# A change to a kernel

A Trainium2 kernel in raw Bass. Each change is traced through the code before it is run; then its result is given, and at the end why.

## The inputs

From the reference program:

~~~python
D_MODEL = 2048
BATCH = 1
SEQ = 256
DEPTH = 1
S5_WIDTH = D_MODEL // 2
S5_GROUP = 16
S5_GROUPS = S5_WIDTH // S5_GROUP
S5_STATE = 64
S5_DT_MIN = 0.001
S5_DT_MAX = 0.1
DN_HEADS = 8
DN_DK = 128
DN_DV = 128
DN_QK_WIDTH = DN_HEADS * DN_DK
DN_V_WIDTH = DN_HEADS * DN_DV
DN_CONV = 4
DN_CHUNK = 64
DN_DT_MIN = 0.001
DN_DT_MAX = 0.1
FFN_DIM = 5632
FFN_CONV = 3
NORM_EPS = 1e-6
OFF_U = S5_WIDTH
OFF_QKV = OFF_U + 2 * DN_QK_WIDTH + DN_V_WIDTH
OFF_Z = OFF_QKV + DN_V_WIDTH
OFF_BETA = OFF_Z + DN_HEADS
OFF_ALPHA = OFF_BETA + DN_HEADS
OFF_GS = OFF_ALPHA + D_MODEL
N_IN = OFF_GS + D_MODEL
SPLITS = [OFF_U, OFF_QKV, OFF_Z, OFF_BETA, OFF_ALPHA, OFF_GS]
GRID_W = 64
CTX_LEN = 256
D_MIX = D_MODEL
D_ATTN = D_MIX // 2
D_RWKV = D_MIX - D_ATTN
HEAD_DIM = 64
N_HEADS_A = D_ATTN // HEAD_DIM
N_KV_HEADS = 4
GQA_GROUP = N_HEADS_A // N_KV_HEADS
WINDOW = 128
BLOCK = 128
BAND = BLOCK + 2 * WINDOW
ROPE_BASE = 10000.0
RWKV_HEAD = 64
N_HEADS_R = D_RWKV // RWKV_HEAD
def setup_inputs(seed=0):
    out = dict(first_inputs(seed))
    for name, value in second_inputs(seed + 1).items():
        if name != "x":
            out[name + "_2"] = value
    return out
def setup_inputs(seed=0):
    import zlib
    import numpy as np
    out = dict(_drawn_inputs(seed))
    spreads = {}
    factors = {'mix_norm_w': 4.271,
     's5_log_dt': 38.352,
     's5_a_re': 64.0,
     's5_a_im': 38.128,
     's5_b_re': 52.584,
     's5_b_im': 54.912,
     's5_c_re': 53.32,
     's5_c_im': 53.736,
     'dn_norm_w': 8.0,
     'ffn_norm_w': 3.855,
     'final_norm_w': 2.742,
     'ada_b_2': 2.781,
     'norm1_g_2': 5.249,
     'norm2_g_2': 26.113,
     'attn_sink_2': 8.0,
     'w_up_2': 13.557,
     'k_k_2': 200.0,
     'k_a_2': 5.173,
     'lnx_g_2': 172.43,
     'lnx_b_2': 200.0,
     'w0_2': 3.664}
    for name, (base, spread) in spreads.items():
        noise = np.random.default_rng([zlib.crc32(name.encode()), seed]).standard_normal(out[name].shape)
        drawn = base * np.exp(spread * noise) if base else spread * noise
        out[name] = jnp.asarray(drawn.astype(out[name].dtype))
    for name, factor in factors.items():
        out[name] = (out[name] * factor).astype(out[name].dtype)
    return out
~~~

## The kernel

This version passes the check below. Parts that the changes do not touch are left out, as marked.

~~~python
import concourse.bass as bass
from concourse import mybir
from contextlib import ExitStack
import numpy as np
F32 = mybir.dt.float32
F32R = mybir.dt.float32r
U32 = mybir.dt.uint32
ALU = mybir.AluOpType
ACT = mybir.ActivationFunctionType
AX = mybir.AxisListType
ds = bass.ds
P = 128
T = 256
# ... lines 14 to 20 left out
C = 64
NCH = T // C
PIECE = 8
PW = PIECE * P
# ... lines 25 to 32 left out
        self.sem, self.names, self.k = sem, names, 0
    def did(self, name):
        assert self.names[self.k % len(self.names)] == name, (self.names[self.k % len(self.names)], name)
        self.k += 1
        return self.sem
    def at(self, i, name):
        return self.sem, i * len(self.names) + (self.names.index(name) + 1)
    def before(self, i, bodies=1):
# ... lines 41 to 43 left out
ROUND0, _r = {}, 0
for _n, _c in PHASES:
    ROUND0[_n] = _r
# ... lines 47 to 65 left out
def program(nc, d):
    ctx = ExitStack()
    with ctx:
        base = (nc.sbuf_base + 63) // 64 * 64
        def sb(name, shape, offset, dt=F32):
            return nc.alloc_sbuf_tensor_at(name, [P] + list(shape), dt, offset=base + int(offset * KB))
        def sem(name):
            return ctx.enter_context(nc.semaphore(name))
# ... lines 74 to 76 left out
        raw = sb("raw", [4, 2 * PW], 16)
# ... lines 78 to 91 left out
        H0, A0, TMP = 87.75, 119.75, 191.75
# ... lines 93 to 159 left out
        po = [ctx.enter_context(nc.psum_tensor(f"po{n}", [P, 512], F32)) for n in range(4)]
# ... lines 161 to 164 left out
        landed = [sem(f"landed{n}") for n in range(4)]
        hi_ready, lo_ready, used = sem("hi_ready"), sem("lo_ready"), sem("used")
# ... lines 167 to 178 left out
        sa = steps("split_act", "hi0 hi1 hi2 hi3")
# ... lines 180 to 185 left out
        def load_round(sp, src, rnd, n, first=False, chunks=range(4), ring=4):
            for c in chunks:
# ... lines 188 to 190 left out
                sp.dma_start(raw[:, c % ring, :], src(n, c)).then_inc(landed[c], 16)
        def split_hi(act, rnd, k, width=PW, ring=4):
            if k >= 8:
                rnd, k = rnd + 1, k - 8
            if k % 2 == 0:
                act.wait_ge(landed[k // 2], rnd * 16 + 16)
            act.wait_ge(used, rnd * 8 + k - 3)
            act.activation(w_hi[:, k % 4, 0:width], raw[:, k // 2 % ring, (k % 2) * PW:(k % 2) * PW + width],
                           ACT.Copy).then_inc(hi_ready, 1)
        def split_lo(dve, rnd, k, width=PW, ring=4):
# ... lines 201 to 203 left out
            dve.tensor_tensor(w_lo[:, k % 4, 0:width], raw[:, k // 2 % ring, (k % 2) * PW:(k % 2) * PW + width],
                              w_hi[:, k % 4, 0:width].bitcast(F32), ALU.subtract).then_inc(lo_ready, 1)
        def products(pe, rnd, k, tiles, bank, act_hi, act_lo, first, last, turn=None, split=None):
# ... lines 207 to 209 left out
            for n, (s, t) in enumerate(tiles):
# ... lines 211 to 219 left out
        def project(pe, phase, rounds, act_hi, act_lo, k_tiles, r_off=0, t_off=0, split=None):
            per = 8 if k_tiles == 8 else 4
            with pe.Fori(0, rounds) as i:
                rnd = i + (ROUND0[phase] + r_off)
                for k in range(8):
                    o = k if k_tiles == 8 else k // 2
                    half = 0 if k_tiles == 8 else k % 2
                    turn = None
                    if half == 0:
                        turn = i * (per // 4) + (TURN0[phase] + t_off + o // 4)
                    products(pe, rnd, k, [(s, half * 8 + s) for s in range(8)], o % 4, act_hi, act_lo,
                             half == 0, half == 1 or k_tiles == 8, turn, split if k < 2 else None).then_inc(used, 1)
        def project_down(pe, phase, first=0, last=4):
            with pe.Fori(first, last) as i:
                for q in range(24):
                    rnd, k, o, s = i * 3 + (ROUND0[phase] + q // 8), q % 8, q // 6, q % 6
                    tiles = [(t, s * 8 + t) for t in range(8 if s < 5 else 4)]
                    products(pe, rnd, k, tiles, o, f_hi, f_lo, s == 0, s == 5,
                             i + TURN0[phase] if s == 0 else None).then_inc(used, 1)
        def down_width(q):
            return PW // 2 if q % 6 == 5 else PW
# ... lines 241 to 247 left out
        def sum_act(act, phase, i, o, p):
            act.wait_ge(*freed(phase, i, 4, o))
            act.wait_ge(tile_sum, i * 4 + (17 * p + 1 + o))
            settle(act)
# ... lines 252 to 276 left out
        def split_quarter_act(act, q, out_hi, n, shift=None, h=hf):
            act.wait_ge(*nb_v.at(n, HQ[q]))
            if shift is None:
                last = act.activation(out_hi[:, 4 * q:4 * q + 4, :], h[:, 4 * q:4 * q + 4, :], ACT.Copy)
# ... lines 281 to 283 left out
            last.then_inc(sa.did(f"hi{q}"), 1)
        def split_quarter_dve(dve, m, q, out_lo, out_hi, shift=None, h=hf):
            s = slice(4 * q, 4 * q + 4)
            dve.wait_ge(*sa.at(m, f"hi{q}"))
            if shift is None:
                last = dve.tensor_tensor(out_lo[:, s, :], h[:, s, :], out_hi[:, s, :].bitcast(F32), ALU.subtract)
            else:
                for t in range(4 * q, 4 * q + 4):
                    last = dve.scalar_tensor_tensor(out_lo[:, t, :], h[:, t, :], shift(t),
                                                    out_hi[:, t, :].bitcast(F32), ALU.add, ALU.subtract)
# ... lines 294 to 300 left out
        def split_act(act, m, out_hi, n, shift=None):
            for q in range(4):
                act.wait_ge(*nv.at(n, ("h0", "h1", "h2", "h")[q]))
                if shift is None:
                    act.activation(out_hi[:, 4 * q:4 * q + 4, :], hf[:, 4 * q:4 * q + 4, :], ACT.Copy)\
                       .then_inc(sa.did(f"hi{q}"), 1)
                else:
                    for t in range(4 * q, 4 * q + 4):
                        last = act.activation(out_hi[:, t, :], hf[:, t, :], ACT.Identity, bias=shift(t))
                    last.then_inc(sa.did(f"hi{q}"), 1)
        def freed(phase, i, per, o, r_off=0):
            return free[o % 4], i * (per // 4) + (TURN0[phase] + r_off + o // 4 + 1)
        def all_freed(eng, phase):
            for n in range(4):
                eng.wait_ge(free[n], TURN0[phase])
        def settle(eng):
            eng.sem_inc(settled, 1)
        def quarters(bank):
            return bank[:].rearrange("p (m s) -> p m s", m=4)
        def b4(n):
            return quarters(pa[n])
        ADA_S5, ADA_DN, ADA_ATT = 10, 6, 8
        ada_landed = [sem("ada_landed0"), sem("ada_landed1")]
        ada_used, ada_copied, ada_cols, ada_read = sem("ada_used"), sem("ada_copied"), sem("ada_cols"), sem("ada_read")
        cv_in, ada_zero, ada_sel_set = sem("cv_in"), sem("ada_zero"), sem("ada_sel_set")
        cva = steps("cva", "silu")
        q_names = " ".join
        s5_in, s5_ct_in = [sem("s5_in0"), sem("s5_in1")], [sem("s5_ct_in0"), sem("s5_ct_in1")]
        io_in, mask_in = sem("io_in"), sem("mask_in")
        s5ca = steps("s5_coef_act", "dt mag sin half")
        s5cv = steps("s5_coef_dve", "p1 p2 done")
        s5t, s5r = steps("s5_turns", "f2"), steps("s5_whole", "f0 f1")
        s5c = steps("s5_scaled", "c0 c1")
        s5g = steps("s5_trig", "sp sn hs sq cos")
        s5v = steps("s5_v", "c2 c3 v0 v1 v2 zr zi x0 x1 x2")
        s5_bu, s5_read, s5_sum, s5_gelu = sem("s5_bu"), sem("s5_read"), sem("s5_sum"), sem("s5_gelu")
        gate_done = sem("gate_done")
        una, unp = steps("unit_act", q_names([f"sq{p}" for p in range(8)] + ["sqrt"])), \
            steps("unit_pe", q_names([f"sum{p}" for p in range(8)] + [f"bc{p}" for p in range(8)]))
        unv = steps("unit_dve", q_names(["zero one hot s0 s1 eps rec"] + [f"mul{p}" for p in range(8)]))
# ... lines 341 to 343 left out
        dna = steps("dn_a", q_names(["e1 bv"] + [f"vn{c}" for c in range(NCH)] + ["sq o"]))
        dnv = steps("dn_v", q_names(["df kb el qg kg kd em at aqm aq init"]
                                    + [f"ur{c} st{c}" for c in range(NCH)] + ["var"]))
        dnp = steps("dn_p", q_names(["eg be gc kt kk kq vt"] + [f"ks{c} vn{c} o{c} st{c}" for c in range(NCH)] + ["sum"]))
        dn_wide = sem("dn_wide")
        dnta, dntv = steps("dn_tail_a", "sqrt"), steps("dn_tail_v", "rec o1 o2")
        inv = [(sem(f"inv_pe{a}"), sem(f"inv_dve{a}"), tuple(v[:, 2 * a:2 * a + 2, :] for v in (i_a, i_t, i_tt, i_p)),
                pa[2 * a:2 * a + 2], "tt") for a in range(2)]
        branch_done = sem("branch_done")
        glu_v = steps("glu_v", "out")
        mrg_v, mrg_a, mrg_lo = steps("mrg_v", "sum"), sem("mrg_hi"), sem("mrg_lo")
        branch_lo, ones_set = sem("branch_lo"), sem("ones_set")
        conv_sum = sem("conv_sum")
        CONV0 = 72
        ff_silu, ff_prod, ff_hi, ff_lo = sem("ff_silu"), sem("ff_prod"), sem("ff_hi"), sem("ff_lo")
        def bc4(ap):
            return ap.broadcast_to([P, 4, P])
        def ada_load(sp, m):
            if m >= 2:
                sp.wait_ge(ada_used, m - 1)
            sp.dma_start(raw[:, 2 + m % 2, :], d["ada"][m:m + 1].rearrange("a p w -> p (a w)"))\
              .then_inc(ada_landed[m % 2], 16)
        def ada_chunk(pe, m, bank):
            c = m % 4
            pe.wait_ge(ada_landed[m % 2], (m // 2 + 1) * 16)
            w = raw[:, 2 + m % 2, :]
            for t in range(4):
                mm = pe.matmul(bank[32 * t:32 * t + 2, :], cve[:, 4 * c + t, :], w[:, t * 512:t * 512 + 512],
                               start=c == 0, stop=c == 3)
            mm.then_inc(ada_used, 1)
        def ada_columns(pe, b, row, out):
            pe.wait_ge(ada_copied, b + 1)
            for s in range(4):
                mm = pe.matmul(out[:, 2 * s:2 * s + 2], row[:, s * P:s * P + P], ada_sel[:], start=True, stop=True)
            mm.then_inc(ada_cols, 1)
        def ada_act(act, b, row, bank):
            act.wait_ge(ada_used, b * 4 + 4)
            if b:
                act.wait_ge(ada_cols, b)
            act.activation(row[:], bank[:], ACT.Copy).then_inc(ada_copied, 1)
# ... lines 384 to 394 left out
        def pieces(pe, phase, rounds, r_off, act_hi, act_lo, k_tiles, bank, guard):
            per = 8 if k_tiles == 8 else 4
            for i in range(rounds):
                rnd = ROUND0[phase] + r_off + i
                for k in range(8):
                    o = k if k_tiles == 8 else k // 2
                    half = 0 if k_tiles == 8 else k % 2
                    if half == 0:
                        guard(pe, i * per + o)
                    pe.wait_ge(lo_ready, rnd * 8 + k + 1)
                    for s in range(8):
                        t = half * 8 + s
                        hi, lo = (w[:, k % 4, s * P:s * P + P] for w in (w_hi, w_lo))
                        first, end = half == 0 and s == 0, (k_tiles == 8 or half == 1) and s == 7
# ... lines 409 to 413 left out
                    mm.then_inc(used, 1)
# ... lines 415 to 424 left out
        def s5_coef_act(act):
            act.activation(s_w[:, 0, :], pcol("log_dt", 0, 32), ACT.Exp).then_inc(s5ca.did("dt"), 1)
            for _ in range(3):
# ... lines 428 to 432 left out
            act.activation(s_w[:, 7, :], s_w[:, 3, :], ACT.Sin, scale=0.5).then_inc(s5ca.did("half"), 1)
            yield
        def s5_coef_dve(dve, link):
# ... lines 436 to 441 left out
            link(dve.tensor_scalar(w(4), w(4), MAGIC, None, ALU.subtract))
# ... lines 443 to 447 left out
            dve.wait_ge(*s5ca.at(0, "half"))
# ... lines 449 to 451 left out
            link(dve.tensor_scalar(w(8), w(8), 1.0, None, ALU.subtract))
# ... lines 453 to 465 left out
            link(dve.tensor_tensor(w(6), w(6), w(7), ALU.subtract))
# ... lines 467 to 470 left out
        ADA_AT = [[] for _ in range(S5_N)]
        ADA_END = [(b + 1) * S5_N // ADA_S5 - 1 for b in range(ADA_S5)]
        for _b in range(ADA_S5):
            _first = _b * S5_N // ADA_S5
# ... lines 475 to 489 left out
        def gate_out(act, n):
            act.wait_ge(used, (ROUND0["w_in"] + 10) * 8 + 2 * n + 2)
            act.activation(gates[:, n, :], gate_bank(n), ACT.Copy).then_inc(free[n % 4], 1)
        def gate_sigmoid(act, i):
            act.wait_ge(free[3], TURN0["w_in"] + 10 + i + 1)
            s = slice(4 * i, 4 * i + 4)
            act.activation(gates[:, s, :], gates[:, s, :], ACT.Sigmoid).then_inc(gate_done, 1)
        def s5_act(act):
            def turns(n):
# ... lines 499 to 501 left out
                act.activation(s_fr[:, n % 2, :], s_io[:], ACT.Copy, scale=th, bias=MAGIC).then_inc(s5r.did("f0"), 1)
                act.wait_ge(*s5r.at(n, "f0"))
                act.activation(s_fr[:, n % 2, :], s_fr[:, n % 2, :], ACT.Copy, bias=-MAGIC).then_inc(s5r.did("f1"), 1)
# ... lines 505 to 525 left out
            def cosine(n):
# ... lines 527 to 529 left out
                act.activation(s_cos[:, n % 2, :], s_hs[:], ACT.Copy, scale=-2.0, bias=1.0).then_inc(s5g.did("cos"), 1)
# ... lines 531 to 566 left out
        def s5_dve(dve):
# ... lines 568 to 572 left out
            def readout_weights(n):
# ... lines 574 to 579 left out
                dve.scalar_tensor_tensor(s_cp[:, 0, q, 32 * q:32 * q + 32], re, cr, s_c1[:, b, 0, :],
                                         ALU.mult, ALU.subtract).then_inc(s5v.did("c2"), 1)
                dve.scalar_tensor_tensor(s_cp[:, 1, q, 32 * q:32 * q + 32], re, nci, s_c1[:, b, 1, :],
                                         ALU.mult, ALU.subtract).then_inc(s5v.did("c3"), 1)
            turns(0)
            for n in range(S5_N):
# ... lines 586 to 616 left out
                dve.tensor_tensor(s_x[:, b, :, :], s_x[:, b, :, :], s_p[:], ALU.subtract).then_inc(s5v.did("x2"), 1)
# ... lines 618 to 869 left out
        def narrow(bank, first=0):
# ... lines 871 to 945 left out
        def dn_act(act, i):
# ... lines 947 to 965 left out
            for c in range(NCH):
                _, r = tok(c)
# ... lines 968 to 1028 left out
            dve.tensor_tensor(i_a[:], b4(0), i_a[:], ALU.mult).then_inc(dnv.did("at"), 1)
# ... lines 1030 to 1203 left out
        j_inv = {x: pair(f"j_inv_{x}", [4, C], A0 + 20 + 2 * n, 1) for n, x in enumerate("cl")}
        j_p, j_work = pair("j_p", [4, C], 76, 1), pair("j_work", [4, C], 78, 1)
        k_ah, k_g = pair("k_ah", [4, T], A0 + 24, 4), pair("k_g", [4, T], R2, 4)
        k_vt = sb("k_vt", [8, P], R2 + 8)
        k_rh = pair("k_rh", [2, T], R2 + 12, 2)
        k_bk = pair("k_bk", [2, 8, P], RAW, 8)
        k_nv = pair("k_nv", [4, 2, P], 16, 4)
        k_ab, k_ak = pair("k_ab", [2, 4, C], 24, 2), pair("k_ak", [2, 4, C], 60, 2)
# ... lines 1212 to 1223 left out
        k_u = [sb("k_u0", [P], R3 + 7.25), sb("k_u1", [P], R4 + 9)]
        k_S, k_ur = pair("k_S", [P], 84.5, 0.5), pair("k_ur", [P], 85.5, 0.5)
        o_hi = sb("o_hi", [KD, T], A0, F32R)
        o_lo = sb("o_lo", [KD, T], A0 + 16, F32R)
        def order(e):
            return range(NCH) if e == 0 else range(NCH - 1, -1, -1)
# ... lines 1230 to 1250 left out
        pre_a = {x: steps(f"pre_a_{x}", "vs s0 s1 a0 t0 a1 t1 pk vt gi0 g0 bk0 gi1 g1 bk1 nv0 nv1") for x in "cl"}
        pre_v = {x: steps(f"pre_v_{x}", " ".join(f"cs{e} kd{e} b0{e} b1{e} kh{e} an{e} ah{e}" for e in range(2))
# ... lines 1253 to 1256 left out
        ch_a = {x: steps(f"ch_a_{x}", by_chunk([], lambda s, end, zero: ([] if zero or end else ["sg{e}_{s}"])
                         + ["u{e}_{s}"], x)) for x in "cl"}
        ch_v = {x: steps(f"ch_v_{x}", " ".join(
# ... lines 1260 to 1268 left out
        X, I, inv_bank = (pa[2], po[2]), (pa[0], po[0], pa[1], po[1]), (pa[3], po[3])
# ... lines 1270 to 1554 left out
        def half(a):
            return slice(64 * a, 64 * a + 64)
        def off(x):
            return 0 if x == "c" else T
        def rk_pool(pool):
            def load(j, n, landed):
                pool.dma_start(k_w[:, n:n + 2], d["rk_w"][ds(j, 1), :, n:n + 2, :].rearrange("a p n c -> p (a n) c"))\
                    .then_inc(landed, 16)
# ... lines 1563 to 1594 left out
        def slot(x, q):
            return 2 * q + (x == "l")
# ... lines 1597 to 1600 left out
        def two(bank, first=0):
# ... lines 1602 to 1604 left out
        def prep_pe(pe, j, x, q):
            A, V, Q = pre_a[x], pre_v[x], pre_p[x]
            H, U = cols_of(x), slot(x, q)
            pe.wait_ge(k_up_in, j * 16 + 16)
            if x == "l":
                pe.wait_ge(*pre_v["c"].at(j, "kk"))
            elif not first_unit(j, x):
                pe.wait_ge(*pre_v["l"].at(j - 1, "kk"))
            settle(pe)
            for n, name in enumerate("sa"):
                for e in range(2):
                    pe.matmul(I[e][:, n * T:n * T + T], k_w[half(e), n, :], zl[half(e), n, H], start=True, stop=True)\
                      .then_inc(Q.did(f"{name}{e}"), 1)
            yield
            pe.wait_ge(*A.at(j, "vs"))
# ... lines 1620 to 1624 left out
            mm.then_inc(Q.did("vt"), 1)
            yield
            for e in range(2):
                pe.wait_ge(*V.at(j, f"kh{e}"))
                if e:
                    pe.wait_ge(*A.at(j, "vt"))
# ... lines 1631 to 1636 left out
                mm.then_inc(Q.did(f"bk{e}"), 1)
# ... lines 1638 to 1654 left out
            pe.wait_ge(*V.at(j, "ah1"))
            pe.wait_ge(*A.at(j, "a1"))
            heads(0, I[0:2], (k_bh[0], k_ah[1]), (k_ah[0], k_bh[1]))[1].then_inc(Q.did("hd0"), 1)
            pe.wait_ge(*A.at(j, "bk1"))
            heads(0, I[2:4], k_kh, k_ah)[1].then_inc(Q.did("hd1"), 1)
            yield
            pe.wait_ge(*Q.at(j, "hd0"))
            for e, mm in enumerate(heads(1, I[0:2], (k_bh[0], k_ah[1]), (k_ah[0], k_bh[1]))):
                mm.then_inc(Q.did(f"im{e}"), 1)
            pe.wait_ge(*Q.at(j, "hd1"))
            for e, mm in enumerate(heads(1, I[2:4], k_kh, k_ah)):
                mm.then_inc(Q.did(f"nt{e}"), 1)
            yield
            pe.wait_ge(*V.at(j, "nt1"))
# ... lines 1669 to 1678 left out
            for e in range(2):
                mm[e].then_inc(Q.did(f"nv{e}"), 1)
            if x == "l":
                pe.wait_ge(*V.at(j, "rh1"))
                heads(0, I[0:2], k_bh, k_rh)[1].then_inc(Q.did("bh"), 1)
                pe.wait_ge(*Q.at(j, "bh"))
                for e, mm in enumerate(heads(1, I[0:2], k_bh, k_rh)):
                    mm.then_inc(Q.did(f"ab{e}"), 1)
            yield
            if x == "l":
                pe.wait_ge(*V.at(j, "ab1"))
                heads(0, I[0:2], k_kh, k_rh)[1].then_inc(Q.did("kh"), 1)
                pe.wait_ge(*Q.at(j, "kh"))
                for e, mm in enumerate(heads(1, I[0:2], k_kh, k_rh)):
                    mm.then_inc(Q.did(f"ak{e}"), 1)
            pe.wait_ge(*A.at(j, "nv0"))
            pe.wait_ge(*A.at(j, "pk"))
            pe.matmul(I[2][:, 0:T], k_pick[0:32], k_rows[0:32], start=True, stop=True).then_inc(Q.did("sum"), 1)
            if x == "l":
                pe.wait_ge(*V.at(j, "bo2"))
                pe.wait_ge(*A.at(j, "nv1"))
                pe.matmul(I[3][:, 0:T], k_bd[:], k_bo[:], start=True, stop=True).then_inc(Q.did("bonus"), 1)
            yield
            yield
        def norm_pick(act, row):
            return act.activation(k_pick[0:32].rearrange("p (a c) -> p a c", a=2),
                                  ident[0:32, ds(row, 2)].unsqueeze(2).broadcast_to([32, 2, 64]), ACT.Copy)
        def prep_act(act, j, x, q):
            A, V, Q = pre_a[x], pre_v[x], pre_p[x]
            U = slot(x, q)
            B = slice(2 * U, 2 * U + 2)
            act.activation(k_vs[:], zv[:, ds(j, 1), cols_of(x)].rearrange("p a t -> p (a t)"), ACT.Copy)\
               .then_inc(A.did("vs"), 1)
            for n, (out, col) in enumerate(((k_s, "w0"), (k_a, "a0"))):
                for e in range(2):
                    act.wait_ge(*Q.at(j, f"a{e}"))
                    settle(act)
                    act.activation(out[e][:], I[e][:, n * T:n * T + T], ACT.Sigmoid,
                                   bias=par[:, ds(j + (COL[col] + 8 * e), 1)]).then_inc(A.did(f"{'sa'[n]}{e}"), 1)
                    if n:
                        act.wait_ge(*A.at(j, f"a{e}"))
                        settle(act)
                        act.activation(k_kd[e][:], k_a[e][:], ACT.Identity, bias=k_oka[:, ds(j, 1)],
                                       scale=par[:, ds(j + COL["k_a"], 1)]).then_inc(A.did(f"t{e}"), 1)
            norm_pick(act, j * 2 + (16 if x == "c" else 2)).then_inc(A.did("pk"), 1)
            yield
            act.wait_ge(*Q.at(j, "vt"))
            act.activation(k_vt[:, B], two(I[2]), ACT.Copy).then_inc(A.did("vt"), 1)
            for e in range(2):
                act.wait_ge(*V.at(j, f"cs{e}"))
                act.activation(k_gi[e][:], k_cs[e][:], ACT.Exp, scale=DECAY).then_inc(A.did(f"gi{e}"), 1)
                act.activation(k_g[e][:, U], k_cs[e][:], ACT.Exp, scale=-DECAY).then_inc(A.did(f"g{e}"), 1)
                yield
                act.wait_ge(*Q.at(j, f"bk{e}"))
                act.activation(k_bk[e][:, :, B], I[3 - e][:].rearrange("p (m n c) -> p m n c", m=2, n=2), ACT.Copy)\
                   .then_inc(A.did(f"bk{e}"), 1)
# ... lines 1735 to 1737 left out
            for e in range(2):
                act.wait_ge(*Q.at(j, f"nv{e}"))
                act.activation(k_nv[e][:, U], two(I[2 + e]), ACT.Copy).then_inc(A.did(f"nv{e}"), 1)
            yield
            yield
        def prep_dve(dve, j, x, q):
            A, V, Q = pre_a[x], pre_v[x], pre_p[x]
            H, U = cols_of(x), slot(x, q)
            def then(ins, name):
                ins.then_inc(V.did(name), 1)
                dve.wait_ge(*V.at(j, name))
            def signal(ins, name):
                ins.then_inc(V.did(name), 1)
# ... lines 1751 to 1754 left out
            zr_j = tile(zr, slice(0, T))
            yield
            for e in range(2):
                dve.wait_ge(*A.at(j, f"s{e}"))
                s, b = (k_s[e][:], k_cs[e][:]) if e == 0 else (k_s[e][:, ::-1], k_cs[e][:, ::-1])
                signal(dve.tensor_tensor_scan(b, k_rst[:], s, 0.0, ALU.mult, ALU.add), f"cs{e}")
                dve.wait_ge(*A.at(j, f"t{e}"))
                then(dve.tensor_tensor(k_kd[e][:], k_kd[e][:], tile(zk), ALU.mult), f"kd{e}")
                then(dve.tensor_tensor(k_bh[e][:], k_kk[:, H], k_a[e][:], ALU.mult), f"b0{e}")
                dve.wait_ge(*A.at(j, f"gi{e}"))
                signal(dve.tensor_tensor(k_bh[e][:], k_bh[e][:], k_gi[e][:], ALU.mult), f"b1{e}")
                signal(dve.tensor_tensor(k_kh[e][:], k_kd[e][:], k_gi[e][:], ALU.mult), f"kh{e}")
                dve.wait_ge(*A.at(j, f"g{e}"))
                ah, kk, g = (v.rearrange("p (c s) -> p c s", c=NCH) for v in (k_ah[e][:, U], k_kk[:, H], k_g[e][:, U]))
                now, ago = (slice(1, C), slice(0, C - 1)) if e == 0 else (slice(0, C - 1), slice(1, C))
                edge = slice(0, 1) if e == 0 else slice(C - 1, C)
# ... lines 1771 to 1773 left out
            if x == "l":
                for e in range(2):
                    dve.wait_ge(*A.at(j, f"g{e}"))
                    signal(dve.tensor_tensor(k_rh[e][:, q], zr_j, k_g[e][:, U], ALU.mult), f"rh{e}")
# ... lines 1778 to 1787 left out
            dve.wait_ge(*A.at(j, "g1"))
            for e in range(2):
                dve.wait_ge(*Q.at(j, f"im{e}"))
                signal(dve.tensor_tensor(j_a[x][e][:], narrow(I[e]), all4(6), ALU.mult), f"im{e}")
            for e in range(2):
                m = 6 + 2 * e
                dve.wait_ge(*Q.at(j, f"nt{e}"))
                signal(dve.tensor_tensor(k_nt[e][:], narrow(I[2 + e]), all4(m), ALU.mult), f"nt{e}")
            yield
            if x == "l":
                for e in range(2):
                    m = 7 + 2 * e
                    dve.wait_ge(*Q.at(j, f"ab{e}"))
                    signal(dve.tensor_tensor(k_ab[e][:, q], narrow(I[e]), all4(m), ALU.mult), f"ab{e}")
            yield
            if x == "l":
                for e in range(2):
                    m = 7 + 2 * e
                    dve.wait_ge(*Q.at(j, f"ak{e}"))
                    signal(dve.tensor_tensor(k_ak[e][:, q], narrow(I[e]), all4(m), ALU.mult), f"ak{e}")
            dve.wait_ge(*Q.at(j, "sum"))
            signal(dve.scalar_tensor_tensor(k_kk[:, other], raw_k, kk_col, I[2][:, 0:T], ALU.mult, ALU.mult), "kk")
            if x == "l":
                dve.wait_ge(*Q.at(j, "bonus"))
# ... lines 1812 to 1814 left out
        def inverse_pe(pe, j, x):
            yield
            pe.wait_ge(j_done[1][1], inv_no(j, x) * 17 + 3)
            settle(pe)
            for l in range(1, 6):
                inv_mask_pe(pe, inv_no(j, x), jinv[x], l)
                yield
                inv_sum_pe(pe, inv_no(j, x), jinv[x], l)
                yield
        def inverse_act(act, j, x):
            yield
        def inverse_dve(dve, j, x):
            dve.wait_ge(*pre_v[x].at(j, "im1"))
            inv_first_dve(dve, inv_no(j, x), jinv[x])
            yield
            for l in range(1, 6):
                inv_mask_dve(dve, inv_no(j, x), jinv[x], l)
                yield
                inv_sum_dve(dve, inv_no(j, x), jinv[x], l)
                yield
        def chunk_pe(pe, j, x, q):
            A, V, Q = ch_a[x], ch_v[x], ch_p[x]
            U = slot(x, q)
            for s in range(NCH):
                zero, end = x == "c" and s == 0, x == "l" and s == NCH - 1
                if s == 0:
                    for e in range(2):
                        pe.wait_ge(j_done[e][1], inv_no(j, x) * 17 + 17)
                    if x == "l":
                        pe.wait_ge(*ch_v["c"].at(j, f"sb1_{NCH - 1}"))
                    elif not isinstance(j, int) or j > 0:
                        pe.wait_ge(*po_v.at(j - 1, "y1"))
                if not zero:
                    for e in range(2):
                        c = order(e)[s]
                        if s:
                            pe.wait_ge(*V.at(j, f"sa{e}_0" if x == "c" and s == 1 else f"sb{e}_{s - 1}"))
                        pe.matmul(X[e][half(c % 2), P:2 * P], k_ah[e][:, U, c * C:c * C + C], k_S[e][:],
                                  start=True, stop=True).then_inc(Q.did(f"ks{e}_{s}"), 1)
                yield
                for e in range(2):
                    c = order(e)[s]
                    r, n = half(c % 2), c // 2
                    if zero:
                        pe.wait_ge(*pre_a[x].at(j, f"nv{e}"))
                    else:
                        pe.wait_ge(*V.at(j, f"ur{e}_{s}"))
                    settle(pe)
                    for a in range(2):
                        rhs = k_nv[e][r, U, n, half(a)] if zero else k_ur[e][r, half(a)]
                        mm = pe.matmul(X[e][r, P + 64 * a:P + 64 * a + 64], j_inv[x][e][r, 2 * a + n, :], rhs,
                                       start=True, stop=True)
                    mm.then_inc(Q.did(f"u{e}_{s}"), 1)
                yield
                for e in range(2):
                    c = order(e)[s]
                    r, n = half(c % 2), c // 2
                    blk = 2 * U + n
                    pe.wait_ge(*A.at(j, f"u{e}_{s}"))
                    if not end:
                        settle(pe)
                        for m, w in enumerate((k_u[e][r], k_vt[r, blk, :])):
                            for a in range(2):
                                mm = pe.matmul(X[e][half(a), 64 * a:64 * a + 64], k_bk[e][r, m, blk, half(a)], w[:, half(a)],
                                               start=m == 0, stop=m == 1)
                    if x == "l":
                        o = slice(T + c * C, T + c * C + C)
                        pe.matmul(X[e][:, o], k_S[e][:], k_rh[e][:, q, c * C:c * C + C], start=True, stop=False)
                        for a in range(2):
                            pe.matmul(X[e][half(a), o], k_u[e][r, half(a)], k_ab[e][r, q, 2 * a + n, :],
                                      start=False, stop=False)
                            mm = pe.matmul(X[e][half(a), o], k_vt[r, blk, half(a)], k_ak[e][r, q, 2 * a + n, :],
                                           start=False, stop=True)
                    mm.then_inc(Q.did(f"d{e}_{s}"), 1)
                yield
        def chunk_act(act, j, x, q):
            for s in range(NCH):
                for e in range(2):
                    if (x == "c" and s == 0) or (x == "l" and s == NCH - 1):
                        continue
                    last = order(e)[s] * C + (C - 1 if e == 0 else 0)
                    if s == 0:
                        act.wait_ge(*ch_v["c"].at(j, f"sb{e}_{NCH - 1}"))
                    else:
                        act.wait_ge(*ch_v[x].at(j, f"sa{e}_0" if x == "c" and s == 1 else f"sb{e}_{s - 1}"))
                    act.activation(k_sg[e][:], k_S[e][:], ACT.Copy, scale=k_g[e][:, slot(x, q), last:last + 1])\
                       .then_inc(ch_a[x].did(f"sg{e}_{s}"), 1)
                yield
                for e in range(2):
                    r = half(order(e)[s] % 2)
                    act.wait_ge(*ch_p[x].at(j, f"u{e}_{s}"))
                    act.activation(k_u[e][r], X[e][r, P:2 * P], ACT.Copy).then_inc(ch_a[x].did(f"u{e}_{s}"), 1)
                yield
                yield
        def chunk_dve(dve, j, x, q):
            V, Q = ch_v[x], ch_p[x]
            U = slot(x, q)
            for s in range(NCH):
                zero, end = x == "c" and s == 0, x == "l" and s == NCH - 1
                if not zero:
                    for e in range(2):
                        c = order(e)[s]
                        r, n = half(c % 2), c // 2
                        dve.wait_ge(*Q.at(j, f"ks{e}_{s}"))
                        dve.wait_ge(*pre_a[x].at(j, f"nv{e}"))
                        dve.tensor_tensor(k_ur[e][r], k_nv[e][r, U, n, :], X[e][r, P:2 * P], ALU.subtract)\
                           .then_inc(V.did(f"ur{e}_{s}"), 1)
                yield
                yield
                for e in range(2):
                    if end:
                        continue
                    c = order(e)[s]
                    last = c * C + (C - 1 if e == 0 else 0)
                    g = k_g[e][:, U, last:last + 1]
                    dve.wait_ge(*Q.at(j, f"d{e}_{s}"))
                    if zero:
                        dve.tensor_scalar(k_S[e][:], X[e][:, 0:P], g, None, ALU.mult).then_inc(V.did(f"sa{e}_{s}"), 1)
                    else:
                        dve.wait_ge(*ch_a[x].at(j, f"sg{e}_{s}"))
                        dve.scalar_tensor_tensor(k_S[e][:], X[e][:, 0:P], g, k_sg[e][:], ALU.mult, ALU.add)\
                           .then_inc(V.did(f"sb{e}_{s}"), 1)
                yield
        def post_pe(pe, j, q):
            yield
            pe.wait_ge(*po_v.at(j, "y1"))
            settle(pe)
# ... lines 1942 to 1951 left out
        def post_act(act, j, q):
            act.wait_ge(*ch_p["l"].at(j, f"d0_{NCH - 1}"))
            act.activation(k_y[:], X[0][:, T:T2], ACT.Copy).then_inc(po_a.did("y0"), 1)
            yield
            act.wait_ge(*po_p.at(j, "gate"))
            act.activation(k_gt[:], I[2][:, 0:T], ACT.Copy).then_inc(po_a.did("gt"), 1)
# ... lines 1958 to 1965 left out
        def post_dve(dve, j, q):
# ... lines 1967 to 1972 left out
            dve.wait_ge(*ch_p["l"].at(j, f"d1_{NCH - 1}"))
            dve.tensor_tensor(k_y[:], X[1][:, T:T2], k_y[:], ALU.add).then_inc(po_v.did("y1"), 1)
# ... lines 1975 to 1995 left out
        def first_keys_dve(dve):
# ... lines 1997 to 2000 left out
            for e in range(2):
                dve.memset(X[e][:, 0:P], 0.0).then_inc(home, 1)
            dve.wait_ge(home, 5)
            dve.sem_inc(k0v.did("zero"), 1)
# ... lines 2005 to 2014 left out
        def load_ada_att(sp):
            sp.wait_ge(hi_ready, ROUND0["w_out2"] * 8)
            sp.wait_ge(lo_ready, ROUND0["w_out2"] * 8)
            for m in range(4 * (ADA_S5 + ADA_DN), 96):
# ... lines 2019 to 2024 left out
        def down_and_norms_act(act):
            for i in range(4):
                for q in range(24):
                    split_hi(act, i * 3 + (ROUND0["ffn_down"] + q // 8), q % 8 + LOOK, down_width(q + LOOK))
# ... lines 2029 to 2056 left out
        def down_and_norms_dve(dve, link):
# ... lines 2058 to 2063 left out
            for i in range(4):
                for q in range(24):
                    rnd = i * 3 + (ROUND0["ffn_down"] + q // 8)
                    if q % 6 == 5:
                        o = q // 6
                        n = i * 4 + o
                        dve.wait_ge(used, rnd * 8 + q % 8 + 1)
# ... lines 2071 to 2120 left out
        def block2_pool(pool):
            pool.wait_ge(used, 8 * ROUND0["ffn_down"])
# ... lines 2123 to 2131 left out
        def block2_act(act, round_act):
            def on_kv(i, rnd, k):
                if k % 2:
                    act.wait_ge(used, rnd * 8 + k + 1)
                    settle(act)
                    act.activation(kv[:, ds(k // 2, 1), :], po[k // 2][:], ACT.Copy).then_inc(free[k // 2], 1)
# ... lines 2138 to 2142 left out
            for r in range(6, 10):
                for k in range(8):
                    rnd = r + ROUND0["w_in2"]
                    split_hi(act, rnd, k + LOOK)
                    if r < 8 and k % 2:
                        act.wait_ge(used, rnd * 8 + k + 1)
                        act.activation(q[:, (r - 6) * 4 + k // 2, :], po[k // 2][:, 0:T], ACT.Copy).then_inc(free[k // 2], 1)
# ... lines 2150 to 2160 left out
            for n, src in enumerate((q, zr)):
                for m in range(2):
                    s = slice(8 * n + 4 * m, 8 * n + 4 * m + 4)
                    act.activation(o_hi[:, s, :], src[:, 4 * m:4 * m + 4, :], ACT.Copy).then_inc(sa.did(f"hi{2 * n + m}"), 1)
# ... lines 2165 to 2171 left out
        def block2_dve(dve, round_dve, conv):
# ... lines 2173 to 2179 left out
            def shift_round(dst, n0, base_n, at0, wide=True):
                def body(i, rnd, k):
                    if k % 2:
                        o = k // 2
                        dve.wait_ge(used, rnd * 8 + k + 1)
# ... lines 2185 to 2189 left out
            def low_round(i, rnd, k):
                if k % 2:
                    o = k // 2
                    dve.wait_ge(used, rnd * 8 + k + 1)
# ... lines 2194 to 2202 left out
            for r in range(6, 10):
                for k in range(8):
                    rnd = r + ROUND0["w_in2"]
                    if r >= 8 and k % 2:
                        o, n = k // 2, (r - 8) * 4 + k // 2
                        dve.wait_ge(used, rnd * 8 + k + 1)
# ... lines 2209 to 2280 left out
        def chunk_rows(name, per=1):
# ... lines 2282 to 2284 left out
        def load_phase(sp, phase, name, rounds, first=False, between=None, after=None):
# ... lines 2286 to 2330 left out
        def _(sp):
# ... lines 2332 to 2346 left out
        def _(pool):
# ... lines 2348 to 2354 left out
        def _(act):
# ... lines 2356 to 2423 left out
        def _(dve):
# ... lines 2425 to 2533 left out
        def _(pe):
# ... lines 2535 to 2542 left out
            def w_in_rounds(rounds, stream):
                for r in rounds:
                    for k in range(8):
                        o, half = k // 2, k % 2
# ... lines 2547 to 2595 left out
    same = (t[:, None] // C) == (t[None, :] // C)
# ... lines 2597 to 2601 left out
    before = same & (t[:, None] < t[None, :])
# ... lines 2603 to 2613 left out
    two = np.arange(16)
# ... lines 2615 to 2636 left out
    one = lambda v: np.pad(np.asarray(v, f32)[:, None], ((0, P - len(v)), (0, 0)))
# ... lines 2638 to 2683 left out
    out["w_out2"] = tiles(np.concatenate([w_out[q_cols], w_out[1024:]], 0))
# ... lines 2685 to 2706 left out
    same = (t[:, None] // C) == (t[None, :] // C)
# ... lines 2708 to 2734 left out
~~~

## The check

Each version is built for the chip and then run in the instruction-level simulator with its race detector on. The run must end, and the outputs must be finite and agree with the reference within bounds. A version can fail by a data race, a semaphore race, a deadlock, NaN or inf, wrong values, a read of memory that it has not written, or a refusal by the build. The simulator fills memory that was never written with NaN and refuses most reads of bytes that still belong to an earlier tile.

## Change 1, to the kernel above

~~~diff
--- before.py
+++ after.py
@@ -1832,6 +1832,23 @@
                 yield
                 inv_sum_dve(dve, inv_no(j, x), jinv[x], l)
                 yield
+        XU = X[::-1]
+        def own_products_pe(pe, x, q, e, s):
+            U = slot(x, q)
+            c = order(e)[s]
+            r, n = half(c % 2), c // 2
+            blk = 2 * U + n
+            if not (x == "l" and s == NCH - 1):
+                for a in range(2):
+                    mm = pe.matmul(X[e][half(a), 64 * a:64 * a + 64], k_bk[e][r, 1, blk, half(a)], k_vt[r, blk, half(a)],
+                                   start=True, stop=False)
+            if x == "l":
+                o = slice(T + c * C, T + c * C + C)
+                pe.matmul(X[e][:, o], k_S[e][:], k_rh[e][:, q, c * C:c * C + C], start=True, stop=False)
+                for a in range(2):
+                    mm = pe.matmul(X[e][half(a), o], k_vt[r, blk, half(a)], k_ak[e][r, q, 2 * a + n, :],
+                                   start=False, stop=False)
+            return mm
         def chunk_pe(pe, j, x, q):
             A, V, Q = ch_a[x], ch_v[x], ch_p[x]
             U = slot(x, q)
@@ -1840,17 +1857,28 @@
                 if s == 0:
                     for e in range(2):
                         pe.wait_ge(j_done[e][1], inv_no(j, x) * 17 + 17)
+                    pe.wait_ge(*pre_a[x].at(j, "bk1"))
                     if x == "l":
-                        pe.wait_ge(*ch_v["c"].at(j, f"sb1_{NCH - 1}"))
+                        pe.wait_ge(*pre_v["l"].at(j, "ak1"))
+                        for e in range(2):
+                            pe.wait_ge(*ch_v["c"].at(j, f"sb{e}_{NCH - 1}"))
                     elif not isinstance(j, int) or j > 0:
                         pe.wait_ge(*po_v.at(j - 1, "y1"))
-                if not zero:
+                else:
+                    for e in range(2):
+                        pe.wait_ge(*V.at(j, f"sa{e}_0" if x == "c" and s == 1 else f"sb{e}_{s - 1}"))
+                settle(pe)
+                if zero:
+                    for e in range(2):
+                        own_products_pe(pe, x, q, e, s)
+                else:
                     for e in range(2):
                         c = order(e)[s]
-                        if s:
-                            pe.wait_ge(*V.at(j, f"sa{e}_0" if x == "c" and s == 1 else f"sb{e}_{s - 1}"))
-                        pe.matmul(X[e][half(c % 2), P:2 * P], k_ah[e][:, U, c * C:c * C + C], k_S[e][:],
-                                  start=True, stop=True).then_inc(Q.did(f"ks{e}_{s}"), 1)
+                        mm = pe.matmul(XU[e][half(c % 2), P:2 * P], k_ah[e][:, U, c * C:c * C + C], k_S[e][:],
+                                       start=True, stop=True)
+                        if e == 0:
+                            mm.then_inc(Q.did(f"ks0_{s}"), 1)
+                    own_products_pe(pe, x, q, 0, s).then_inc(Q.did(f"ks1_{s}"), 1)
                 yield
                 for e in range(2):
                     c = order(e)[s]
@@ -1860,30 +1888,29 @@
                     else:
                         pe.wait_ge(*V.at(j, f"ur{e}_{s}"))
                     settle(pe)
+                    if e == 0 and not zero:
+                        own_products_pe(pe, x, q, 1, s)
                     for a in range(2):
                         rhs = k_nv[e][r, U, n, half(a)] if zero else k_ur[e][r, half(a)]
-                        mm = pe.matmul(X[e][r, P + 64 * a:P + 64 * a + 64], j_inv[x][e][r, 2 * a + n, :], rhs,
+                        mm = pe.matmul(XU[e][r, P + 64 * a:P + 64 * a + 64], j_inv[x][e][r, 2 * a + n, :], rhs,
                                        start=True, stop=True)
                     mm.then_inc(Q.did(f"u{e}_{s}"), 1)
                 yield
+                for e in range(2):
+                    pe.wait_ge(*A.at(j, f"u{e}_{s}"))
+                settle(pe)
                 for e in range(2):
                     c = order(e)[s]
                     r, n = half(c % 2), c // 2
                     blk = 2 * U + n
-                    pe.wait_ge(*A.at(j, f"u{e}_{s}"))
                     if not end:
-                        settle(pe)
-                        for m, w in enumerate((k_u[e][r], k_vt[r, blk, :])):
-                            for a in range(2):
-                                mm = pe.matmul(X[e][half(a), 64 * a:64 * a + 64], k_bk[e][r, m, blk, half(a)], w[:, half(a)],
-                                               start=m == 0, stop=m == 1)
+                        for a in range(2):
+                            mm = pe.matmul(X[e][half(a), 64 * a:64 * a + 64], k_bk[e][r, 0, blk, half(a)], k_u[e][r, half(a)],
+                                           start=False, stop=True)
                     if x == "l":
                         o = slice(T + c * C, T + c * C + C)
-                        pe.matmul(X[e][:, o], k_S[e][:], k_rh[e][:, q, c * C:c * C + C], start=True, stop=False)
                         for a in range(2):
-                            pe.matmul(X[e][half(a), o], k_u[e][r, half(a)], k_ab[e][r, q, 2 * a + n, :],
-                                      start=False, stop=False)
-                            mm = pe.matmul(X[e][half(a), o], k_vt[r, blk, half(a)], k_ak[e][r, q, 2 * a + n, :],
+                            mm = pe.matmul(X[e][half(a), o], k_u[e][r, half(a)], k_ab[e][r, q, 2 * a + n, :],
                                            start=False, stop=True)
                     mm.then_inc(Q.did(f"d{e}_{s}"), 1)
                 yield
@@ -1903,7 +1930,7 @@
                 for e in range(2):
                     r = half(order(e)[s] % 2)
                     act.wait_ge(*ch_p[x].at(j, f"u{e}_{s}"))
-                    act.activation(k_u[e][r], X[e][r, P:2 * P], ACT.Copy).then_inc(ch_a[x].did(f"u{e}_{s}"), 1)
+                    act.activation(k_u[e][r], XU[e][r, P:2 * P], ACT.Copy).then_inc(ch_a[x].did(f"u{e}_{s}"), 1)
                 yield
                 yield
         def chunk_dve(dve, j, x, q):
@@ -1917,7 +1944,7 @@
                         r, n = half(c % 2), c // 2
                         dve.wait_ge(*Q.at(j, f"ks{e}_{s}"))
                         dve.wait_ge(*pre_a[x].at(j, f"nv{e}"))
-                        dve.tensor_tensor(k_ur[e][r], k_nv[e][r, U, n, :], X[e][r, P:2 * P], ALU.subtract)\
+                        dve.tensor_tensor(k_ur[e][r], k_nv[e][r, U, n, :], XU[e][r, P:2 * P], ALU.subtract)\
                            .then_inc(V.did(f"ur{e}_{s}"), 1)
                 yield
                 yield
~~~

### Trace

1. The diff in order.
   - New `XU = X[::-1]`, so XU[0]=po[2] and XU[1]=pa[2], while X[0]=pa[2] and X[1]=po[2]. New `own_products_pe` opens the state group (X[e] columns 0:128) with k_bk index 1 and k_vt, and for "l" opens the output group (columns 256 + c*64) with k_S, k_rh, k_vt and k_ak.
   - `chunk_pe` start: new waits on `bk1`, `ak1` and both `sb`, with the waits for s>0 gathered in front. One settle is added.
   - ks products move to XU[e]. `ks1` is now raised by the last matmul of `own_products_pe(.., 0, s)`.
   - Second stage: own products of e=1 are put before u0, and u goes to XU[e].
   - Third stage: both `u` waits come first, then the k_u products with start=False.
   - ACT's u copy and DVE's ur read use XU.

2. Names and operands. P=128, C=64, T=256, and a bank holds 512 fp32. Columns 0:128 hold the state, 128:256 hold ks/u and 256:512 hold the output, all inside one 2 KiB bank. `X` is a tuple, so the reversal is legal. `k_bk[e][r, 1, blk, half(a)]` with `k_vt[r, blk, half(a)]` is the old m=1 pair. Operands and output shapes are unchanged.

3. Can `own_products_pe` return an unset mm? For "c", `x == "l" and ...` is false, so the state loop runs. For "l" at s=3 the state loop is skipped but the output loop sets mm. `.then_inc(Q.did("ks1_s"))` always has an instruction.

4. Does ks1 still cover the ks product of e=1? Matmuls complete in program order on TensorE, so the increment on a later matmul implies the earlier one. The did order is ks0, ks1, u0, u1, d0, d1, as before.

5. Bank conflicts in the first stage. After ks0, DVE reads XU[0]=po[2]. Meanwhile TensorE writes ks1 into pa[2] and own products of e=0 into X[0]=pa[2]. These are different banks. After ks1, DVE reads pa[2] for ur1. TensorE waits on `ur0`, then writes own products of e=1 and u0 into po[2], whose DVE read is finished by ur0. Again no shared bank.

6. Second and third stages. ACT reads po[2] after u0 while u1, behind `ur1`, goes to pa[2]. ACT reads pa[2] after u1, and TensorE waits for both `A.at(j, "u{e}_s")` before the third stage. d0 releases DVE to read pa[2] while e=1 writes po[2]. The next step waits on both sb (or sa). `post_act` reads X[0] after d0_3 while TensorE touches only X[1]. The reason for the swap is visible here, and the accesses are ordered.

7. Moved reads. k_vt and k_bk are now read at s=0's first stage. ACT writes vt before bk0 and bk1 in its own sequence, and `bk1` is waited for. k_ak is covered by `ak1`, and k_ab comes earlier in DVE's sequence. k_S for both e is covered by the sb/sa waits. k_rh is written before ab and ak. All have writers before the read.

8. Could `ak1` or `bk1` close a wait cycle? TensorE's ak products sit in `prep_pe`, and the chunk already needs the finished inverse of the same x. The interleaving of generators is in left-out lines. `inverse_pe` yields eleven times, while ak follows im1 by few yields, and the old code read k_ak in this same step. Nothing printed shows a cycle.

9. Accumulation bits. The Trainium skill's PSUM page states that a matmul with first_mm clears the bits of the whole 2 KiB bank over the 32-partition quadrants it writes, leaving the data, and that a later matmul without it overwrites where the bit is clear. Does any start=True now fall between `start=True, stop=False` of the own products and the `start=False` k_u product in the same bank and quadrants?

10. First trip, x="c", s=0 (zero). Own products of e=0: a=0 writes pa[2] rows 0-63, columns 0:64, and a=1 writes rows 64-127, columns 64:128, both start=True. The row halves differ, so neither clears the other. Own products of e=1 do the same in po[2]. Then u0: c=0, r=half(0), output `XU[0][r, P + 64 * a:...]` = po[2] rows 0-63 with `start=True`. This clears every bit of po[2] in quadrants 0 and 1, the open state block of e=1, a=0 included. u1: c=order(1)[0]=3, r=half(1), output pa[2] rows 64-127, start=True, clearing the open block of e=0, a=1.

11. Third stage of that trip. The k_u product for e=0, a=1 goes to pa[2] rows 64-127, columns 64:128 with `start=False`. The bit is clear, so it overwrites, and the k_vt product there is lost. For e=0, a=0 the bit is still set and it adds. For e=1, a=0 is lost and a=1 survives. DVE then forms k_S from `X[e][:, 0:P]` with one head's v·k term missing in each direction.

12. Did the removed form avoid this? It issued m=0 start and m=1 in direct succession, after u was finished and copied, and only then the output group's start. No foreign start came between, so the group was whole.

13. Middle trip, x="l", s=1. In `own_products_pe` the state blocks open, then `pe.matmul(X[e][:, o], k_S..., start=True, stop=False)` covers all 128 partitions, so all four quadrants of the bank are cleared. Both state blocks lose their bits at once for both e. The output group is then open; u1 (c=2, r=half(0)) clears pa[2] rows 0-63, and u0 (c=1, r=half(1)) clears po[2] rows 64-127. The later k_ab product overwrites in those halves, losing the k_S·k_rh and k_vt·k_ak terms.

14. Last trip, x="l", s=3: no state group. For e=0, c=3; for e=1, c=0. u1 clears pa[2] rows 0-63 and u0 clears po[2] rows 64-127 after the output groups open there, so half of each last output chunk keeps only the k_ab term.

15. Would anything other than numbers show it? The overwritten values are finite products, and the off-diagonal state blocks stay at the 0.0 set by `memset(X[e][:, 0:P], 0.0)`. No unwritten byte is read. The skill says such a kernel gets wrong numbers with no error.

16. Weighing. The cross-engine ordering, the increments and the new waits hold on the printed lines; the interleaving is unseen. The cleared bits are certain on every schedule, since they follow from TensorE's own program order, from the first unit onward. The v·k update is a main term of the recurrent state and of its readout, so the error should exceed the bounds. The forecast is finite but wrong values.

Verdict before the run: it gives wrong values (chance of passing: 4 in 100).

### Result

The version failed with a data race.

~~~text
PsumBankConflict: PSUM bank conflict (core 0): PE WRITE(po2) and the earlier PE WRITE(po2) both use PSUM bank 2, partitions 0-31, and nothing orders them: the earlier instruction is PE instruction #15388 and engine PE is only synchronized with PE instructions through #15385. PSUM collision: two Tensor Engine matmuls from different row tiles (stationary operands at SBUF partitions 64 and 0, tiling mode 64x64) write the same PSUM bank quadrant (partitions 0-63 and 0-63) without ordering. The PE array runs different row tiles of one tiling mode concurrently; on trn2 this is NRT error 1004 (PSUM_COLLISION) at 4 or more fp32 columns per matmul and silently wrong sums at 1-2 columns.
Prior Instruction I-21118 :  PE Matmult out=[dt.float32@po2_set:[[512, 64], [1, 64]]] in=[dt.float32@k_vt_182_set+65664:[[1024, 64], [1, 64]], dt.float32@k_bk1_186_set+132224:[[2048, 64], [1, 64]]] start_tensor_calc=True stop_tensor_calc=False tile_size=(64, 64) tile_position=(64, 0) 
Current Instruction I-21122 :  PE Matmult out=[dt.float32@po2_set+128:[[512, 64], [1, 64]]] in=[dt.float32@k_nv0_187_set:[[1024, 64], [1, 64]], dt.float32@j_inv_c0_170_set:[[256, 64], [1, 64]]] start_tensor_calc=True stop_tensor_calc=True tile_size=(64, 64) tile_position=(0, 0) 
~~~

## Why change 1 failed

Another version passed the same check. Against the failing version (the hunks that bear on the fault; 2 others are left out):

~~~diff
--- before.py
+++ after.py
@@ -1832,23 +1844,6 @@
                 yield
                 inv_sum_dve(dve, inv_no(j, x), jinv[x], l)
                 yield
-        XU = X[::-1]
-        def own_products_pe(pe, x, q, e, s):
-            U = slot(x, q)
-            c = order(e)[s]
-            r, n = half(c % 2), c // 2
-            blk = 2 * U + n
-            if not (x == "l" and s == NCH - 1):
-                for a in range(2):
-                    mm = pe.matmul(X[e][half(a), 64 * a:64 * a + 64], k_bk[e][r, 1, blk, half(a)], k_vt[r, blk, half(a)],
-                                   start=True, stop=False)
-            if x == "l":
-                o = slice(T + c * C, T + c * C + C)
-                pe.matmul(X[e][:, o], k_S[e][:], k_rh[e][:, q, c * C:c * C + C], start=True, stop=False)
-                for a in range(2):
-                    mm = pe.matmul(X[e][half(a), o], k_vt[r, blk, half(a)], k_ak[e][r, q, 2 * a + n, :],
-                                   start=False, stop=False)
-            return mm
         def chunk_pe(pe, j, x, q):
             A, V, Q = ch_a[x], ch_v[x], ch_p[x]
             U = slot(x, q)
@@ -1857,28 +1852,17 @@
                 if s == 0:
                     for e in range(2):
                         pe.wait_ge(j_done[e][1], inv_no(j, x) * 17 + 17)
-                    pe.wait_ge(*pre_a[x].at(j, "bk1"))
                     if x == "l":
-                        pe.wait_ge(*pre_v["l"].at(j, "ak1"))
-                        for e in range(2):
-                            pe.wait_ge(*ch_v["c"].at(j, f"sb{e}_{NCH - 1}"))
+                        pe.wait_ge(*ch_v["c"].at(j, f"sb1_{NCH - 1}"))
                     elif not isinstance(j, int) or j > 0:
                         pe.wait_ge(*po_v.at(j - 1, "y1"))
-                else:
-                    for e in range(2):
-                        pe.wait_ge(*V.at(j, f"sa{e}_0" if x == "c" and s == 1 else f"sb{e}_{s - 1}"))
-                settle(pe)
-                if zero:
-                    for e in range(2):
-                        own_products_pe(pe, x, q, e, s)
-                else:
+                if not zero:
                     for e in range(2):
                         c = order(e)[s]
-                        mm = pe.matmul(XU[e][half(c % 2), P:2 * P], k_ah[e][:, U, c * C:c * C + C], k_S[e][:],
-                                       start=True, stop=True)
-                        if e == 0:
-                            mm.then_inc(Q.did(f"ks0_{s}"), 1)
-                    own_products_pe(pe, x, q, 0, s).then_inc(Q.did(f"ks1_{s}"), 1)
+                        if s:
+                            pe.wait_ge(*V.at(j, f"sa{e}_0" if x == "c" and s == 1 else f"sb{e}_{s - 1}"))
+                        pe.matmul(X[e][half(c % 2), P:2 * P], k_ah[e][:, U, c * C:c * C + C], k_S[e][:],
+                                  start=True, stop=True).then_inc(Q.did(f"ks{e}_{s}"), 1)
                 yield
                 for e in range(2):
                     c = order(e)[s]
@@ -1888,29 +1872,30 @@
                     else:
                         pe.wait_ge(*V.at(j, f"ur{e}_{s}"))
                     settle(pe)
-                    if e == 0 and not zero:
-                        own_products_pe(pe, x, q, 1, s)
                     for a in range(2):
                         rhs = k_nv[e][r, U, n, half(a)] if zero else k_ur[e][r, half(a)]
-                        mm = pe.matmul(XU[e][r, P + 64 * a:P + 64 * a + 64], j_inv[x][e][r, 2 * a + n, :], rhs,
+                        mm = pe.matmul(X[e][r, P + 64 * a:P + 64 * a + 64], j_inv[x][e][r, 2 * a + n, :], rhs,
                                        start=True, stop=True)
                     mm.then_inc(Q.did(f"u{e}_{s}"), 1)
                 yield
-                for e in range(2):
-                    pe.wait_ge(*A.at(j, f"u{e}_{s}"))
-                settle(pe)
                 for e in range(2):
                     c = order(e)[s]
                     r, n = half(c % 2), c // 2
                     blk = 2 * U + n
+                    pe.wait_ge(*A.at(j, f"u{e}_{s}"))
                     if not end:
-                        for a in range(2):
-                            mm = pe.matmul(X[e][half(a), 64 * a:64 * a + 64], k_bk[e][r, 0, blk, half(a)], k_u[e][r, half(a)],
-                                           start=False, stop=True)
+                        settle(pe)
+                        for m, w in enumerate((k_u[e][r], k_vt[r, blk, :])):
+                            for a in range(2):
+                                mm = pe.matmul(X[e][half(a), 64 * a:64 * a + 64], k_bk[e][r, m, blk, half(a)], w[:, half(a)],
+                                               start=m == 0, stop=m == 1)
                     if x == "l":
                         o = slice(T + c * C, T + c * C + C)
+                        pe.matmul(X[e][:, o], k_S[e][:], k_rh[e][:, q, c * C:c * C + C], start=True, stop=False)
                         for a in range(2):
-                            mm = pe.matmul(X[e][half(a), o], k_u[e][r, half(a)], k_ab[e][r, q, 2 * a + n, :],
+                            pe.matmul(X[e][half(a), o], k_u[e][r, half(a)], k_ab[e][r, q, 2 * a + n, :],
+                                      start=False, stop=False)
+                            mm = pe.matmul(X[e][half(a), o], k_vt[r, blk, half(a)], k_ak[e][r, q, 2 * a + n, :],
                                            start=False, stop=True)
                     mm.then_inc(Q.did(f"d{e}_{s}"), 1)
                 yield
@@ -1930,7 +1915,7 @@
                 for e in range(2):
                     r = half(order(e)[s] % 2)
                     act.wait_ge(*ch_p[x].at(j, f"u{e}_{s}"))
-                    act.activation(k_u[e][r], XU[e][r, P:2 * P], ACT.Copy).then_inc(ch_a[x].did(f"u{e}_{s}"), 1)
+                    act.activation(k_u[e][r], X[e][r, P:2 * P], ACT.Copy).then_inc(ch_a[x].did(f"u{e}_{s}"), 1)
                 yield
                 yield
         def chunk_dve(dve, j, x, q):
@@ -1944,7 +1929,7 @@
                         r, n = half(c % 2), c // 2
                         dve.wait_ge(*Q.at(j, f"ks{e}_{s}"))
                         dve.wait_ge(*pre_a[x].at(j, f"nv{e}"))
-                        dve.tensor_tensor(k_ur[e][r], k_nv[e][r, U, n, :], XU[e][r, P:2 * P], ALU.subtract)\
+                        dve.tensor_tensor(k_ur[e][r], k_nv[e][r, U, n, :], X[e][r, P:2 * P], ALU.subtract)\
                            .then_inc(V.did(f"ur{e}_{s}"), 1)
                 yield
                 yield
~~~

In unit "c" at s=0, own products of e=1 run with c = `order(1)[0]` = 3, so their operands are `k_bk` and `k_vt` rows `half(1)`, starting at partition 64. With a=0 they write `X[1]` = po[2], partitions 0-63: I-21118, `tile_position=(64, 0)`. Then u0, with c=0, reads `j_inv` and `k_nv` rows from partition 0 and writes `XU[0]`, again po[2], partitions 0-63 from column 128: I-21122, `tile_position=(0, 0)`. Between them this generator issues only the a=1 own product, `pe.wait_ge(*pre_a[x].at(j, f"nv{e}"))`, which ACT raises without regard to the own products, and `settle(pe)`, a `sem_inc`. Nothing orders the two writes.

The rule, in the message and in the Trainium skill's PSUM page, is that different row tiles may not write one bank and quadrant concurrently.

Chunks are s for e=0 and 3-s for e=1, always of opposite parity, so swapping banks between directions mixes row tiles. The repair removes `XU` and `own_products_pe`: u and state products of one bank share `r`, the products follow `A.at(j, f"u{e}_{s}")`, and the next step waits for `sa` or `sb`. That cures it.

A chip is harmed: the skill measured error 1004 at four or more fp32 columns, and here there are 64.

The trace in hindsight. Step 10 lists the very pair, "Own products of e=1 do the same in po[2]. Then u0", with c=3 and c=0, but records only output rows and never the operands' start partitions. Step 5 tested each bank only between TensorE and another engine, closing with "Again no shared bank". Step 6 concluded that "the accesses are ordered" from cross-engine waits alone, which is false for the two TensorE writes. Step 15 then assumed that only numbers could show a fault, and step 16 ranked only cleared bits as certain. The slices `half(c % 2)` with c = 3 and 0 give row tiles 64 and 0 on one bank, which was enough to forecast the bank conflict. Step 4's in-order completion covers the ks1 increment; it does not license overlapping writes from two row tiles.

The second fault, `start=True` of u clearing the open group's bits, follows from the skill's zero-region rule. It was not run, since the collision stopped the simulator first. The passing version lacks it: each group starts after u has been copied, and no other group's start falls inside it.

To carry over. When matmuls on sliced partitions are moved or their PSUM banks swapped, list each one's operand start partition beside its bank and output quadrants; two different row tiles of one tiling mode on one bank and quadrant need a completion wait or an explicit drain between them, even on the same engine.
